# A change to a kernel

A Trainium2 kernel in raw Bass. Each change is traced through the code before it is run; then its result is given, and at the end why.

## The inputs

From the reference program:

~~~python
D_MODEL = 1024
BATCH = 1
SEQ = 256
DEPTH = 2
D_CONV_A = 512
CONV_A_WIDTH = 3
D_CONV_B = 512
CONV_B_WIDTH = 31
N_HEADS = 16
HEAD_DIM = 64
D_ATTN = N_HEADS * HEAD_DIM
BLOCK_Q = 128
N_GROUPS = 4
EXPERTS_PER_GROUP = 8
N_EXPERTS = N_GROUPS * EXPERTS_PER_GROUP
TOP_K = 2
D_EXPERT = 512
ROW_CHUNK = 256
LN_EPS = 1e-5
DEEPNORM_ALPHA = (2 * DEPTH) ** 0.25
DEEPNORM_BETA = (8 * DEPTH) ** -0.25
N_EVEN = (DEPTH + 1) // 2
N_ODD = DEPTH // 2
D_IN_EVEN = 3 * D_CONV_A + 2 * D_CONV_B
D_MIX_EVEN = D_CONV_A + D_CONV_B
RMS_EPS = 1e-6
ROPE_THETA = 500000.0
SSD_HEAD_DIM = 64
SSD_D_INNER = D_MODEL
SSD_HEADS = SSD_D_INNER // SSD_HEAD_DIM
SSD_GROUPS = 4
SSD_D_STATE = 128
SSD_CONV = 4
SSD_CHUNK = 256
SSD_CONV_DIM = SSD_D_INNER + 2 * SSD_GROUPS * SSD_D_STATE
DIL_PAIRS = ((128, 1), (512, 4), (2048, 16))
DIL_HEAD_DIM = 64
DIL_HEADS_PER_GROUP = 8
DIL_HEADS = DIL_HEADS_PER_GROUP * len(DIL_PAIRS)
DIL_QKV = DIL_HEADS * DIL_HEAD_DIM
MOBA_HEAD_DIM = 64
def setup_inputs(seed=0):
    out = dict(first_inputs(seed))
    for name, value in second_inputs(seed + 1).items():
        if name != "x":
            out[name + "_2"] = value
    return out
def setup_inputs(seed=0):
    import zlib
    import numpy as np
    out = dict(_drawn_inputs(seed))
    spreads = {}
    factors = {'even_conv_b_bias': 3.97,
     'even_norm_b_b': 7.411,
     'router_group_b': 8.0,
     'router_expert_b': 6.291,
     'even_conv_b_2': 6.188,
     'even_q_norm_2': 8.0,
     'even_k_norm_2': 8.0,
     'odd_norm_w_2': 5.751,
     'odd_q_norm_2': 8.0,
     'odd_k_norm_2': 8.0}
    for name, (base, spread) in spreads.items():
        noise = np.random.default_rng([zlib.crc32(name.encode()), seed]).standard_normal(out[name].shape)
        drawn = base * np.exp(spread * noise) if base else spread * noise
        out[name] = jnp.asarray(drawn.astype(out[name].dtype))
    for name, factor in factors.items():
        out[name] = (out[name] * factor).astype(out[name].dtype)
    return out
~~~

## The kernel

This version passes the check below. Parts that the changes do not touch are left out, as marked.

~~~python
from contextlib import ExitStack
import numpy as np
import concourse.bass as bass
from concourse import mybir
F32 = mybir.dt.float32
I32 = mybir.dt.int32
ALU = mybir.AluOpType
ACT = mybir.ActivationFunctionType
AX = mybir.AxisListType.X
P = 128
TOK = 256
D = 1024
KT = D // P
# ... lines 14 to 52 left out
TURNS = ["x0", "x1", "x2", "x3", "h4", "qk0", "qk1", "qk2", "h5", "qk3", "qk4"]
# ... lines 54 to 63 left out
SSD_TABLES = [
    ("upto", P), ("ssd_add", HEAD_COLS), ("att_add", 4 * HEAD_COLS), ("cos", 16), ("sin", 16),
    ("dt_w", KT * 16), ("conv2_w", 64), ("conv2_b", 16), ("norm4", 8), ("norm5", 8),
# ... lines 67 to 113 left out
def build(nc, a, out, first=0, last=5):
    on = range(first, last + 1)
    turns = [n for n in TURNS if int({"x": n[1:], "h": n[1:], "q": "4" if n in
             ("qk0", "qk1", "qk2") else "5"}[n[0]]) in on]
    turn = {n: k for k, n in enumerate(turns)}
# ... lines 119 to 143 left out
    with ctx:
# ... lines 145 to 147 left out
        def sem(name):
            if name not in sems:
                sems[name] = ctx.enter_context(nc.semaphore(name))
            return sems[name]
# ... lines 152 to 159 left out
        def bank(b):
            return ps[:, b, :]
        def C(name):
            return con[:, CONST[name][0]:CONST[name][1]]
# ... lines 164 to 173 left out
        xT = xT_w.rearrange("p (k t) -> p k t", k=KT)
# ... lines 175 to 211 left out
        moved_T = sem("moved_T")
# ... lines 213 to 488 left out
        def _(pool):
            step = Steps(pool, "pool_step")
            def rotate(grp, gains):
                mul = ALU.mult
                for w in range(2):
# ... lines 494 to 521 left out
                    pool.sem_inc(sem("at_qk"), 1)
# ... lines 523 to 542 left out
        def _(pe):
            def transposes(name, src, ready=lambda t, kk: None, tiles=(0, 1), at=range(4)):
                for b in [2 * t + kk for t in tiles for kk in range(2)]:
                    t, kk = b // 2, b % 2
                    ready(t, kk)
                    for j in range(4):
                        k = 4 * kk + j
                        ins = pe.transpose(bank(at[b])[:, j * P:(j + 1) * P],
                                           src[:, t, k * P:(k + 1) * P], ident)
                    ins.then_inc(transposed, 1)
            def wait_T(name, n=4):
                pe.wait_ge(moved_T, 4 * turn[name] + n)
# ... lines 555 to 561 left out
            def channels(g, b0):
                arrive(pe, g)
                w = slot8[slot(g)]
                for m in range(4):
                    o = ps[:, b0 + m // 2, (m % 2) * TOK:(m % 2 + 1) * TOK]
                    for k in range(KT):
                        ins = pe.matmul(o, w[:, k, m * P:(m + 1) * P], xT[:, k, :],
                                        start=(k == 0), stop=(k == KT - 1))
                ins.then_inc(chunk_done, 1)
            def tokens(g, b0):
                arrive(pe, g)
                w = slot8[slot(g)]
                for t in range(2):
                    for k in range(KT):
                        ins = pe.matmul(bank(b0 + t), xT[:, k, t * P:(t + 1) * P], w[:, k, :],
# ... lines 577 to 582 left out
            def residual(t, n):
                pe.matmul(bank(2 * t + n), C("alpha"), x[:, t, n * 512:(n + 1) * 512],
                          start=True, stop=False, skip_group_check=True)
            def output_tile(g0, n_chunks, mixT, c, t, parts=(0, 1)):
# ... lines 587 to 589 left out
                for n in parts:
                    for k in range(4):
                        ins = pe.matmul(bank(2 * t + n), mixT[:, 4 * c + k, t * P:(t + 1) * P],
# ... lines 593 to 606 left out
            def conv_mixers():
                g = base[CONV]
                pe.wait_ge(sem("padded"), 1)
                for _ in range(4):
                    pe.matmul(ps[:, 7, 0:TOK], xT[:, 0, 0:P], xT[:, 0, :], start=True, stop=True,
# ... lines 612 to 616 left out
                for k0, k1 in PIECES:
                    if k0:
                        pe.wait_ge(sem("piece_in" if k1 < KT else "late_in"), 16)
                    for m in range(4):
                        for k in range(k0, k1):
                            ins = pe.matmul(ps[:, m, 0:TOK], w[:, k, m * P:(m + 1) * P],
                                            xT[:, k, :], start=(k == 0), stop=(k == KT - 1),
# ... lines 624 to 650 left out
            def moe_round(tag, rnd, chunk, arrived, peeled, place, closing=None):
# ... lines 652 to 670 left out
                def quad(i, chunk_at, opening=False, closing=None):
# ... lines 672 to 712 left out
                    def put_back(t, n):
                        return pe.matmul(bank(2 * t + n), back[:, t * P:(t + 1) * P],
# ... lines 715 to 785 left out
            def experts(stage, layer):
                no, name = layer_no(stage), f"x{stage}"
                rw = C("router_w").rearrange("p (l k n) -> p l k n", l=2, k=KT)
                def router(t):
                    for k in range(KT):
# ... lines 791 to 796 left out
                        ins = pe.matmul(ps[:, 6, t * 36:(t + 1) * 36],
                                        xT[:, k, t * P:(t + 1) * P], rw[:, layer, k, :],
# ... lines 799 to 856 left out
                with pe.If(n > SLOTS):
                    pe.sem_inc(sem(f"m{layer}_more_chunk"), 1)
# ... lines 859 to 868 left out
            def stick_breaking():
# ... lines 870 to 877 left out
                def quarter(c, q):
# ... lines 879 to 882 left out
                    if c < 5:
                        for k in range(KT):
                            ins = pe.matmul(ps[:, 6 + q // 2, (q % 2) * TOK:(q % 2 + 1) * TOK],
                                            w[:, k, q * P:(q + 1) * P], xT[:, k, :],
                                            start=(k == 0), stop=(k == KT - 1))
                    else:
                        t = q // 2
                        for k in range(4 * (q % 2), 4 * (q % 2) + 4):
                            ins = pe.matmul(bank(6 + t), xT[:, k, t * P:(t + 1) * P], w[:, k, :],
# ... lines 892 to 894 left out
                def out(t, k):
# ... lines 896 to 903 left out
                    for n in range(2):
                        ins = pe.matmul(bank(STICK_OUT[t] + n), sk_mixT[:, k, t * P:(t + 1) * P],
# ... lines 906 to 963 left out
                for t in range(2):
                    for k in range(KT):
                        ins = pe.matmul(bank(4 + t), xT[:, k, t * P:(t + 1) * P], w[:, k, :],
# ... lines 967 to 1023 left out
            def half(kind, g, part, b, ks=range(KT)):
# ... lines 1025 to 1031 left out
                if kind == "gate":
# ... lines 1033 to 1035 left out
                    for m in ms:
                        for k in range(KT):
                            ins = pe.matmul(ps[:, b + part, (m % 2) * TOK:(m % 2 + 1) * TOK],
                                            w[:, k, m * P:(m + 1) * P], xT[:, k, :],
                                            start=(k == 0), stop=(k == KT - 1))
                else:
                    for k in ks:
                        ins = pe.matmul(bank(b + part), xT[:, k, part * P:(part + 1) * P],
# ... lines 1044 to 1046 left out
            def seven(g, n):
# ... lines 1048 to 1064 left out
                x1, x2 = xT[:, :, 0:P], xT[:, :, P:TOK]
# ... lines 1066 to 1175 left out
            def ssd_dilated():
# ... lines 1177 to 1181 left out
                transposes("h4", at_h, ready, (0,))
                transposes("h4", at_h, ready, (1,))
                wait_T("h4")
# ... lines 1185 to 1189 left out
                for t in range(2):
                    for k in range(KT):
                        ins = pe.matmul(ps[:, 0, t * 16:(t + 1) * 16], xT[:, k, t * P:(t + 1) * P],
# ... lines 1193 to 1210 left out
                def turn_x(u):
# ... lines 1212 to 1214 left out
                    for j in range(4):
                        ins = pe.transpose(bank(2 + u % 2)[:, j * P:(j + 1) * P],
# ... lines 1217 to 1279 left out
                        some(shares.pop(0))
                    if 2 <= n < SSD_HEADS // 2:
                        square_sums(n - 2)
                    if n >= 1:
                        y(n - 1)
                    if n in (0, 2, 4, SSD_HEADS // 2):
                        some(shares.pop(0))
                square_sums(SSD_HEADS // 2 - 2)
                square_sums(SSD_HEADS // 2 - 1)
                attention(0, [(kind, g + 9 + n) for n, kind in enumerate("qkv")], opening=True)
                attention(1, [(kind, g + 12 + n) for n, kind in enumerate("qkv")])
                def early(c):
                    pe.wait_ge(sem("at_proj"), projected[0])
                    pe.wait_ge(sem("ss_y"), 2)
                    output_tile(g + 16, 3, mixT12, c, 0)
                attention(2, [("gate", g + 15)], [lambda: early(0), lambda: early(1)])
                output_tile(g + 16, 3, mixT12, 0, 1)
                pe.wait_ge(sem("at_weighed"), 2)
                pe.wait_ge(sem("at_o_moved"), 6)
                pe.wait_ge(sem("at_pT_moved"), 24)
                weights_T(0, 4)
                weights_T(1, 6)
                output_tile(g + 16, 3, mixT12, 1, 1, parts=(0,))
                pe.wait_ge(sem("at_wT_used"), 1)
                weights_T(2, 4)
                output_tile(g + 16, 3, mixT12, 1, 1, parts=(1,))
                pe.wait_ge(sem("at_mixT"), 1)
                output(g + 16, 3, mixT12, 2)
            def block_attention():
                g = base[MOBA]
                def ready(t, kk):
                    pe.wait_ge(sem(f"h_ready{t}"), (2 if SSD in on else 0) + kk + 1)
                transposes("h5", at_h, ready, (0,))
# ... lines 1313 to 1319 stand in the diff
                for part in range(2):
                    half("gate", g + 3, part, 6)
                no = 1 if SSD in on else 0
                attention(g_no(3), [(kind, g + 4 + n) for n, kind in enumerate("qkv")],
                          opening=True)
                def first_weights():
                    pe.wait_ge(sem("at_weighed"), 2 * no + 1)
                    pe.wait_ge(sem("at_proj"), projected[0])
                    weights_T(0, 0)
                def gate(m):
                    if m == 0:
                        pe.wait_ge(sem("at_wT_used"), spreads[0])
                    half("gate", g + 7, m // 2, 0, range(2, KT) if m % 2 else range(0, 2))
                def early():
                    pe.wait_ge(sem("at_proj"), projected[0])
                    pe.wait_ge(sem("at_mixT"), no + 1)
                    output_tile(g + 8, 2, mixT12, 0, 0)
                attention(g_no(4), [], turned=first_weights,
                          fills=[lambda: gate(0), lambda: gate(1), lambda: gate(2),
                                 lambda: gate(3), early])
                output_tile(g + 8, 2, mixT12, 0, 1, parts=(0,))
                pe.wait_ge(sem("at_weighed"), 2 * no + 2)
                pe.wait_ge(sem("at_pT_moved"), 8 * (g_no(4) + 1))
                weights_T(1, 4)
                output_tile(g + 8, 2, mixT12, 0, 1, parts=(1,))
                pe.wait_ge(sem("at_mixT"), no + 2)
                output(g + 8, 2, mixT12, 1)
            if first != CONV:
                pe.wait_ge(const_in, 32)
            run = {CONV: conv_mixers, MOE0: lambda: experts(MOE0, 0), STICK: stick_breaking,
                   MOE1: lambda: experts(MOE1, 1), SSD: ssd_dilated, MOBA: block_attention}
            for stage in on:
                run[stage]()
        @block.scalar
        def _(act):
# ... lines 1355 to 1360 left out
            def move_T(name, dst, scale=1.0, banks=None, order=range(4), moved=moved_T,
                       at=range(4)):
                for b in banks or (0, 1):
                    act.wait_ge(transposed, 4 * turn[name] + order.index(b) + 1)
                    kk = b % 2
                    act.activation(dst[:, 4 * kk:4 * kk + 4, (b // 2) * P:(b // 2 + 1) * P],
                                   bank(at[b]).rearrange("p (k c) -> p k c", k=4), ACT.Copy,
                                   scale=scale).then_inc(moved, 1)
            def done(g):
                act.wait_ge(chunk_done, g + 1)
            def root(n, at=0):
# ... lines 1372 to 1374 left out
                step.run(act.activation(y, root_w[:, at:at + n], ACT.Ln, scale=-2.0))
                act.activation(y, y, ACT.Exp, scale=-0.5).then_inc(sem("norm_act"), 1)
            def two_banks(b):
                return ps[:, b:b + 2, :]
            def conv_mixers():
                g = base[CONV]
                move_T("x0", xT, banks=(0, 2))
                for c in range(2):
                    done(g + c)
                    src = bank(6).rearrange("p (m t) -> p m t", m=2) if c else ps[:, 0:2, 0:TOK]
# ... lines 1385 to 1390 left out
                for m in (2, 3):
                    act.activation(cv_g[:, m, :], cv_gpad[:, m, 0:TOK], ACT.Identity,
                                   bias=C("conv_bb")[:, m:m + 1], scale=taps[:, m, 0:1])\
                        .then_inc(sem("cv_act_out"), 1)
                done(g + 2)
                act.activation(cv_a.rearrange("p (b m) t -> p b (m t)", b=2), two_banks(4),
                               ACT.Copy).then_inc(sem("cv_act_out"), 1)
                taps = C("conv_a").rearrange("p (m k) -> p m k", m=4)
                act.wait_ge(sem("cv_stages"), 1)
                for m in range(4):
                    act.activation(cv_y[:, m, :], cv_apad[:, m, 0:TOK], ACT.Copy,
                                   scale=taps[:, m, 0:1]).then_inc(sem("cv_act_out"), 1)
# ... lines 1403 to 1406 left out
                for m in range(4):
                    act.activation(cv_mixT[:, 4 + m, :], cv_g[:, m, :], ACT.Silu,
                                   bias=C("norm_b")[:, m:m + 1], scale=C("norm_g")[:, m:m + 1])\
# ... lines 1410 to 1414 left out
            def moe_round(tag, rnd, chunk, first_chunk):
# ... lines 1416 to 1420 left out
                def move_xg(count, ks=slice(4, 8), words=slice(0, 512)):
                    act.wait_ge(s("gathered"), count)
                    act.activation(xg[:, ks, :],
                                   ps[:, 7, words].rearrange("p (k s) -> p k s", s=P),
                                   ACT.Copy).then_inc(s("xg_high"), 1)
# ... lines 1426 to 1429 left out
                def quad(i, closing=False):
                    def move_hidden(e):
                        act.wait_ge(s("turning"), i * QUAD + (n2 * QUAD + e + 1))
                        act.activation(hidT[:, e, :], ps[:, 4 + e % 2, 0:P],
                                       ACT.Copy).then_inc(s("hidden_turned"), 1)
# ... lines 1435 to 1441 left out
                    act.activation(back, ps[:, 4, 0:TOK], ACT.Copy).then_inc(s("back_moved"), 1)
# ... lines 1443 to 1445 left out
                    if closing:
                        act.wait_ge(sem("ln_rows"), 2 * rnd + 1)
                        act.activation(lnr[:, 0, :].rearrange("p (n c) -> p n c", n=2),
                                       two_banks(4), ACT.Copy).then_inc(sem("ln_gain_moved"), 1)
# ... lines 1450 to 1452 left out
                    act.activation(yg[:, 0:512], bank(6), ACT.Copy).then_inc(s("yg_moved"), 1)
# ... lines 1454 to 1457 left out
            def experts(stage, layer):
                move_T(f"x{stage}", xT, banks=(0, 1))
                if stage != first:
                    root(1, 1)
                move_T(f"x{stage}", xT, banks=(2,), moved=sem("router_fed"))
                act.wait_ge(sem("router_fed"), layer_no(stage))
                act.sem_inc(moved_T, 1)
# ... lines 1465 to 1480 left out
            def stick_breaking():
                g = base[STICK]
                if turned_raw:
                    for t in range(2):
                        roots[0] += 1
                        act.wait_ge(sem("norm_dve"), roots[0])
                        act.activation(x[:, t, 512:], bank(2 * t + 1), ACT.Identity,
                                       bias=shift[:, t, 0:1], scale=rstd[:, t, 0:1])\
                            .then_inc(sem("norm_act"), 1)
                    cols = C("ffn_cols")
                    for b in (0, 2):
                        act.wait_ge(transposed, 4 * turn["x2"] + b + 1)
                        for k in range(4):
                            ins = act.activation(
                                xT[:, k, (b // 2) * P:(b // 2 + 1) * P],
                                bank(b)[:, k * P:(k + 1) * P], ACT.Identity,
                                bias=cols[:, KT + k:KT + k + 1], scale=cols[:, k:k + 1])
                        ins.then_inc(moved_T, 1)
                else:
                    move_T("x2", xT)
                def take(c):
# ... lines 1502 to 1504 left out
                    if kind == 2:
                        ins = act.activation(sk_v[:, :, half * 512:(half + 1) * 512],
                                             two_banks(b), ACT.Copy)
                    else:
                        m = KT * kind + 4 * half
                        ins = act.activation(
                            sk_qk[:, m:m + 4].rearrange("p (b m) t -> p b (m t)", b=2),
                            two_banks(b), ACT.Copy, scale=1.0 if kind else 0.125)
                    ins.then_inc(sem("sk_taken"), 1)
                def log_part(pr):
                    act.wait_ge(sem("sk_az"), pr + 1)
                    step.run(act.activation(sk_l[:, pr % 2], sk_l[:, pr % 2], ACT.Exp,
                                            scale=-1.0))
# ... lines 1518 to 1523 left out
                for n in range(SB_PAIRS):
# ... lines 1525 to 1537 left out
                    act.activation(sk_mixT[:, n, :], ps[:, 3, c:c + TOK], ACT.Copy)\
# ... lines 1539 to 1546 left out
            def keep(g, n):
# ... lines 1548 to 1551 left out
                act.activation(kept[n], ps[:, b + (n == 1), 0:TOK], ACT.Copy)\
# ... lines 1553 to 1562 left out
            def head_root(grp, kind):
# ... lines 1564 to 1566 left out
                act.activation(head_y[:, w], head_y[:, w], ACT.Exp, scale=-0.5)\
                    .then_inc(sem("head_y"), 1)
            def attention(grp, out_g, ahead, between=lambda pr: None, late=False):
                if grp in (0, g_no(3)):
                    move_T(qk_turn(grp), at_qkT, gain_of(grp, 0), (0, 2), at=qk_banks(grp))
                else:
                    move_T(qk_turn(grp), at_qkT, gain_of(grp, 0), (2, 0), (2, 3, 0, 1), at=qk_banks(grp))
# ... lines 1574 to 1586 left out
                def move_pT(pr):
# ... lines 1588 to 1591 left out
                    act.activation(at_pT[:, 0, :], ps[:, 4, 0:HEAD_COLS], ACT.Copy)\
# ... lines 1593 to 1608 left out
                keep(q, 0)
                if grp != g_no(3):
                    keep(q, 1)
                exps(0)
                if grp == g_no(3):
                    keep(q, 1)
                keep(q, 2)
                move_pT(0)
                between(0)
                exps(1)
                move_pT(1)
                between(1)
                squared(grp + 1, "q")
                keep(k, 0)
                exps(2)
                keep(k, 1)
                head_root(grp + 1, "q")
                keep(k, 2)
                move_pT(2)
                exps(3)
                squared(grp + 1, "k")
                move_pT(3)
                keep(v, 0)
                head_root(grp + 1, "k")
                keep(v, 1)
                keep(v, 2)
            def spread(grp):
                act.activation(at_wx[grp % 2].rearrange("p t (h d) -> p (t h) d", d=64),
                               at_wt[:, grp].rearrange("p t h -> p (t h)").unsqueeze(2)
                               .broadcast_to([P, 16, 64]), ACT.Copy).then_inc(sem("at_wx"), 1)
            def rms(stage):
                for t in range(2):
                    wait_x(act, stage, (t,))
# ... lines 1642 to 1652 stand in the diff
                    act.activation(dt_v[3], dt_v[2], ACT.Ln, bias=ones[:, 0:1])\
                        .then_inc(sem("ss_soft"), 1)
                    act.activation(dt_v[4][:, 0, :], C("a_log"), ACT.Exp).then_inc(sem("ss_soft"), 1)
                w, b = C("conv2_w").rearrange("p (m k) -> p m k", k=4), C("conv2_b")
                for c in range(4):
                    if c == 2:
                        soft_dt()
                    done(g + c)
                    for m in range(4):
                        src = ps[:, 4 + 2 * (c % 2) + m // 2, (m % 2) * TOK:(m % 2 + 1) * TOK]
                        k = 4 * c + m
                        if c >= 2 and m == 0:
                            act.wait_ge(sem("ss_conv"), 4 * (c - 1))
                        act.activation(ss_pad[:, c % 2, m, 3:3 + TOK], src, ACT.Copy)\
                            .then_inc(sem("ss_taken"), 1)
                        act.activation(xa[:, k, :], src, ACT.Identity, bias=b[:, k:k + 1],
                                       scale=w[:, k, 3:4]).then_inc(sem("ss_taken"), 1)
                silu_table()
                for m in range(16):
                    act.wait_ge(sem("ss_conv"), m + 1)
                    act.activation(xa[:, m, :], xa[:, m, :], ACT.Silu).then_inc(sem("ss_silu"), 1)
                for c in range(2):
                    done(g + 4 + c)
                    act.activation(ss_z[:, 4 * c:4 * c + 4, :]
                                   .rearrange("p (b m) t -> p b (m t)", b=2), two_banks(4 + 2 * c),
                                   ACT.Silu).then_inc(sem("ss_z"), 1)
                roots_table()
                for q, b in enumerate(SSD_BANKS):
                    act.wait_ge(sem("ss_bc"), q + 1)
                    act.activation(ss_cb[:, q, :], ps[:, b, 0:HEAD_COLS], ACT.Copy)\
                        .then_inc(sem("ss_cb"), 1)
                def square(pr):
# ... lines 1685 to 1692 left out
                        act.activation(ss_arg[:, h % 2, :], ss_arg[:, h % 2, :], ACT.Exp)\
                            .then_inc(sem("ss_e"), 1)
                    c = g + 6 + n // 2
                    if n in (0, 2, 4):
                        keep(c, 0)
                        keep(c, 1)
                    if n in (2, 4):
                        squared(0, "qk"[(n - 2) // 2])
                    if n >= 1:
                        square(n - 1)
                    if n in (0, 2, 4):
                        keep(c, 2)
                    if n in (3, 5):
                        head_root(0, "qk"[(n - 3) // 2])
                square(SSD_HEADS // 2 - 1)
                def between(pr):
                    if pr == 0:
                        roots[0] += 1
                        act.wait_ge(sem("norm_dve"), roots[0])
                        step.run(act.activation(ss_root[1], ss_root[0], ACT.Ln, scale=-2.0))
                        act.activation(ss_root[1], ss_root[1], ACT.Exp, scale=-0.5)\
                            .then_inc(sem("norm_act"), 1)
                attention(0, 0, [(kind, g + 9 + n) for n, kind in enumerate("qkv")], between)
                attention(1, 1, [(kind, g + 12 + n) for n, kind in enumerate("qkv")])
                attention(2, 2, [("gate4", g + 15)])
                roots_table()
                act.wait_ge(sem("at_weighed"), 1)
                act.activation(at_em, at_em, ACT.Exp).then_inc(sem("at_em_exp"), 1)
                act.wait_ge(sem("at_weighed"), 2)
                spread(0)
                spread(1)
                act.wait_ge(sem("at_wT"), 1)
                spread(2)
# ... lines 1726 to 1731 stand in the diff
                squared(n, "q")
                keep(g + 1, 0)
                keep(g + 1, 1)
                head_root(n, "q")
                keep(g + 1, 2)
                squared(n, "k")
                keep(g + 2, 0)
                keep(g + 2, 1)
                head_root(n, "k")
                keep(g + 2, 2)
                take("gate5", g + 3, 6)
                roots_table()
                attention(n, 0, [(kind, g + 4 + c) for c, kind in enumerate("qkv")])
                no = 1 if SSD in on else 0
                act.wait_ge(sem("at_weighed"), 2 * no + 1)
                spread(0)
                attention(n + 1, 1, [("gate6", g + 7)], late=True)
                act.wait_ge(sem("at_weighed"), 2 * no + 2)
                spread(1)
            if first != CONV:
                act.wait_ge(const_in, 32)
            run = {CONV: conv_mixers, MOE0: lambda: experts(MOE0, 0), STICK: stick_breaking,
                   MOE1: lambda: experts(MOE1, 1), SSD: ssd_dilated, MOBA: block_attention}
            for stage in on:
                run[stage]()
        @block.vector
        def _(dve):
            step = Steps(dve, "dve_step")
            mul, add, sub, eq = ALU.mult, ALU.add, ALU.subtract, ALU.is_equal
            roots = [0]
            def two_banks(b):
                return ps[:, b:b + 2, :]
            def move_T(name, dst, banks=(2, 3), column=None, order=range(4), at=range(4),
                       gain=None):
                for b in banks:
                    kk = b % 2
                    dve.wait_ge(transposed, 4 * turn[name] + order.index(b) + 1)
                    o = dst[:, 4 * kk:4 * kk + 4, (b // 2) * P:(b // 2 + 1) * P]
                    i = bank(at[b]).rearrange("p (k c) -> p k c", k=4)
                    if gain is not None:
                        ins = dve.tensor_scalar(o, i, gain, 0.125, mul, mul)
                    elif column is None:
                        ins = dve.tensor_copy(o, i)
                    else:
                        f = column[:, 4 * kk:4 * kk + 4].unsqueeze(2).broadcast_to([P, 4, P])
                        ins = dve.tensor_tensor(o, i, f, mul)
                    ins.then_inc(moved_T, 1)
# ... lines 1779 to 1784 left out
            def root_begin(o, i, scale, eps, at=0):
                v, y, w = root_parts(o, at)
                dve.tensor_scalar(v, i, -0.5 * scale, -0.5 * eps, mul, add)\
# ... lines 1788 to 1800 left out
            def inv_root(o, i, scale, eps):
                root_end(o, root_begin(o, i, scale, eps))
# ... lines 1803 to 1807 left out
            def half_statistics(at, t, n):
                step.add(dve.bn_stats(stats[:, t, n, :], bank(at[t] + n)))
            def layer_norm(stage, before_last=lambda: None):
# ... lines 1811 to 1835 left out
                def scaled(t):
# ... lines 1837 to 1841 left out
                    for n in range(2):
                        part = x[:, t, n * 512:(n + 1) * 512]
                        bias = lnr[:, 1, n * 512:(n + 1) * 512] if mixer else bank(6 + n)
# ... lines 1845 to 1849 left out
                if stage == MOE0 and turned_raw:
                    arrived(1)
                    statistics(1)
                    for t in range(2):
# ... lines 1854 to 1857 left out
                        dve.tensor_scalar(x[:, t, 0:512], bank(2 * t), mv[:, t, 0:1],
# ... lines 1859 to 1887 left out
            def conv_mixers():
                g = base[CONV]
                dve.memset(xT[:, 0, :], 0.0).then_inc(sem("padded"), 1)
                step.add(dve.memset(cv_gpad[:, :, 0:CONV_B - 1], 0.0))
                step.add(dve.memset(cv_apad[:, :, 0:CONV_A - 1], 0.0))
                move_T("x0", xT, banks=(1, 3))
                sig = cv_sig.rearrange("p (m t) -> p m t", m=4)
                def gated(c):
                    dve.wait_ge(chunk_done, g + c + 1)
                    dve.wait_ge(sem("cv_act_out"), c + 1)
                    src = bank(7).rearrange("p (m t) -> p m t", m=2) if c else ps[:, 2:4, 0:TOK]
# ... lines 1899 to 1917 left out
                dve.sem_inc(sem("cv_stages"), 1)
# ... lines 1919 to 1942 left out
            def moe_round(tag, rnd, chunk, first_chunk, weigh=None):
# ... lines 1944 to 1961 left out
                def quad(i, closing=False):
# ... lines 1963 to 1984 left out
                    dve.tensor_copy(yg[:, 512:], bank(7)).then_inc(s("yg_moved"), 1)
# ... lines 1986 to 1989 left out
            def experts(stage, layer):
                no = layer_no(stage)
                dve.memset(rankm[:, :, 32:], 0.0).then_inc(sem("padded"), 1)
                move_T(f"x{stage}", xT, banks=(3,))
# ... lines 1994 to 2065 left out
                with dve.If(n > SLOTS):
# ... lines 2067 to 2079 left out
                    for t in range(2):
                        dve.bn_stats(stats[:, t, 0, :], bank(2 * t))\
# ... lines 2082 to 2087 left out
            def stick_breaking():
                g = base[STICK]
                if turned_raw:
                    cols = C("ffn_cols")
                    for b in (1, 3):
                        dve.wait_ge(transposed, 4 * turn["x2"] + b + 1)
                        for k in range(4, 8):
                            ins = dve.tensor_scalar(
                                xT[:, k, (b // 2) * P:(b // 2 + 1) * P],
                                bank(b)[:, (k - 4) * P:(k - 3) * P], cols[:, k:k + 1],
                                cols[:, KT + k:KT + k + 1], mul, add)
                        ins.then_inc(moved_T, 1)
# ... lines 2100 to 2108 left out
                else:
                    move_T("x2", xT)
# ... lines 2111 to 2149 left out
                    if n + 1 < SB_PAIRS:
                        masked(n + 1)
                    logs(n)
                    if n + 1 < SB_PAIRS:
                        magnitude(n + 1)
                        soft(n + 1)
                    if n == 5:
                        add_residual(STICK, 1, STICK_OUT[1])
                    elif n == 6:
                        dve.wait_ge(chunk_done, g + 7)
                        add_residual(STICK, 0, STICK_OUT[0])
                layer_norm(STICK)
            rms_begun = {}
            def rms_begin(no, t):
                dve.wait_ge(sem("h_sq"), 2 * (no - 1) + t + 1)
                rms_begun[no, t] = root_begin(rms_r[:, t], mv[:, t, 0:1], 1.0 / D, RMS_EPS, 2 + t)
            def rms_norm(no, t):
                root_end(rms_r[:, t], rms_begun[no, t], 2 + t)
                for n in range(2):
                    c = slice(n * 512, (n + 1) * 512)
                    dve.tensor_scalar(at_h[:, t, c], x[:, t, c], rms_r[:, t, 0:1], None, mul)\
                        .then_inc(sem(f"h_ready{t}"), 1)
            def mean_squares(grp, kind):
                w = int(kind == "k")
                dve.wait_ge(sem("at_sq"), 2 * grp + w + 1)
                if grp:
                    dve.wait_ge(sem("at_qk"), 2 * (grp - 1) + w + 1)
                step.run(dve.tensor_reduce(head_w[:, w].rearrange("p t h -> p (t h)"),
                                           sq_words(grp).rearrange("p (h d) -> p h d", d=64),
                                           AX, add))
                dve.tensor_scalar(head_v[:, w], head_w[:, w], 1.0 / 64, RMS_EPS, mul, add)\
                    .then_inc(sem("head_v"), 1)
            def x_sums(name):
                low, high = slice(0, 4), slice(4, 8)
                x1, x2 = xT[:, :, 0:P], xT[:, :, P:TOK]
                n0 = 13 if name == "h5" and SSD in on else 0
                dve.wait_ge(moved_T, 4 * turn[name] + 4)
                for n, (a_, b_, op) in enumerate(((x2[:, low], x2[:, high], add),
                                                  (x_sum[0], x1[:, low], sub),
                                                  (x1[:, high], x_sum[1], sub),
                                                  (x1[:, low], x2[:, low], sub))):
                    if n in (1, 2):
                        dve.wait_ge(sem("added"), n0 + n)
                    dve.tensor_tensor(x_sum[n], a_, b_, op).then_inc(sem("added"), 1)
            summed = [0]
            def w_sums(upto):
                for n in range(summed[0], min(upto, 4 * len(sevens))):
                    summed[0] = n + 1
                    c, q = divmod(n, 4)
                    w = slot8[slot(sevens[c])]
                    if q == 0:
                        arrive(dve, sevens[c])
                    if n >= W_SUMS:
                        c6, q6 = divmod(n - W_SUMS, 4)
                        if q6 == 3:
                            dve.wait_ge(chunk_done, sevens[c6] + 1)
                        else:
                            dve.wait_ge(sem("product"), 6 * c6 + FREED_AT[q6])
                    if q in (1, 3):
                        dve.wait_ge(sem("w_sums"), n if q == 1 else n - 1)
                    w11, w12, w21, w22 = (w[:, 4 * a_:4 * a_ + 4, TOK * b_:TOK * b_ + TOK]
                                          for a_ in range(2) for b_ in range(2))
                    a_, b_ = ((w12, w11), (w22, w_sum[(n - 1) % W_SUMS]), (w22, w12),
                              (w21, w_sum[(n - 2) % W_SUMS]))[q]
                    dve.tensor_tensor(w_sum[n % W_SUMS], a_, b_, sub).then_inc(sem("w_sums"), 1)
            def corner(g):
                c, b = seven_no[g], seven_bank(g)
                o11, o22, cross, kind, grp = seven_out(g)
                dve.wait_ge(sem("product"), 6 * c + 5)
                dve.wait_ge(sem("kept"), 3 * c + 2)
                dve.tensor_tensor(kept[1], kept[1], ps[:, b + 1, TOK:], add)\
                    .then_inc(sem("added"), 1)
                if kind == 2 and grp:
# ... lines 2223 to 2230 left out
            def crossed(g):
# ... lines 2232 to 2234 left out
                dve.tensor_tensor(seven_out(g)[2], kept[2].unsqueeze(1).broadcast_to([P, 2, TOK]),
                                  bank(b + 1).rearrange("p (n c) -> p n c", n=2), add)\
                    .then_inc(sem("at_proj"), 1)
            def attention(grp, out_g, mask, g_ahead=None, between=lambda pr: None,
                          last=lambda: None, turned=lambda: None):
                if grp in (0, g_no(3)):
                    move_T(qk_turn(grp), at_qkT, (1, 3), at=qk_banks(grp), gain=gain_of(grp, 1))
                else:
                    move_T(qk_turn(grp), at_qkT, (3, 1), order=(2, 3, 0, 1), at=qk_banks(grp),
# ... lines 2244 to 2267 left out
                def move_o(b):
                    dve.wait_ge(sem("at_mixed"), 4 * grp + 2 * b + 2)
                    dve.tensor_copy(at_oT[:, out_g, 2 * b:2 * b + 2, :],
                                    bank(6 + b).rearrange("p (k t) -> p k t", k=2))\
# ... lines 2272 to 2299 left out
                move_pT(0)
                masked(1)
                corner(q)
                w_ahead(10)
                front(q)
                crossed(q)
                move_pT(1)
                between(1)
                masked(2)
                w_ahead(13)
                mean_squares(grp + 1, "q")
                move_pT(2)
                between(2)
                masked(3)
                w_ahead(16)
                corner(k)
                front(k)
                crossed(k)
                move_o(0)
                mean_squares(grp + 1, "k")
                move_pT(3)
                between(3)
                last()
                move_o(1)
                corner(v)
                front(v)
                crossed(v)
            def ssd_dilated():
                g = base[SSD]
                if MOE1 not in on:
                    rms_begin(1, 0)
                rms_norm(1, 0)
                rms_begin(1, 1)
# ... lines 2333 to 2339 stand in the diff
                d = dt_v
                def steps():
                    dve.wait_ge(sem("ss_dt"), 1)
                    step.run(dve.tensor_tensor(
                        d[0], ps[:, 0, 0:32].rearrange("p (t h) -> p t h", t=2),
                        C("dt_b").unsqueeze(1).broadcast_to([P, 2, 16]), add))
                    dve.scalar_tensor_tensor(d[1], d[0], -1.0, d[0], mul, ALU.max)\
                        .then_inc(sem("ss_a"), 1)
                    dve.wait_ge(sem("ss_soft"), 2)
                    step.run(dve.scalar_tensor_tensor(d[6], d[0], 0.0, d[3], ALU.max, add))
                    dve.scalar_tensor_tensor(d[5], d[6], -1.0,
                                             d[4][:, 0:1, :].broadcast_to([P, 2, 16]), mul, mul)\
                        .then_inc(sem("ss_a"), 1)
                w = C("conv2_w")
                for c in range(4):
                    if c == 2:
                        steps()
                    for m in range(4):
                        k = 4 * c + m
                        dve.wait_ge(sem("ss_taken"), 2 * k + 2)
                        for j in range(2):
                            step.run(dve.scalar_tensor_tensor(
                                xa[:, k, :], ss_pad[:, c % 2, m, j:j + TOK],
                                w[:, 4 * k + j:4 * k + j + 1], xa[:, k, :], mul, add))
                        dve.scalar_tensor_tensor(
                            xa[:, k, :], ss_pad[:, c % 2, m, 2:2 + TOK],
                            w[:, 4 * k + 2:4 * k + 3], xa[:, k, :], mul, add)\
                            .then_inc(sem("ss_conv"), 1)
                dve.wait_ge(sem("ss_cs"), 1)
                step.run(dve.tensor_scalar(
                    d[7], ps[:, 1, 0:32].rearrange("p (t h) -> p t h", t=2), -1.0, None, mul))
                for p0 in (0, 64):
                    dve.tensor_copy(ss_csT[p0:p0 + 16, :], ps[p0:p0 + 16, 1, 64:64 + TOK])\
                        .then_inc(sem("ss_csT"), 1)
                hd = [P, 8, 64]
                for u in range(4):
# ... lines 2376 to 2379 left out
                    dve.tensor_tensor(
                        ss_x[:, t, (u % 2) * 512:(u % 2 + 1) * 512]
                        .rearrange("p (h d) -> p h d", d=64),
                        bank(2 + u % 2).rearrange("p (h d) -> p h d", d=64),
# ... lines 2384 to 2433 left out
                dve.sem_inc(sem("norm_dve"), 1)
                dve.sem_inc(sem("ss_y"), 1)
                roots[0] += 1
                ss_rooted = roots[0]
                def between(pr):
# ... lines 2439 to 2444 left out
                    else:
# ... lines 2446 to 2451 left out
                        dve.sem_inc(sem("ss_y"), 1)
# ... lines 2453 to 2466 left out
                dve.tensor_tensor(wt3, em3, ls.unsqueeze(1).broadcast_to([P, 3, 16]), mul)\
                    .then_inc(sem("at_weighed"), 1)
                dve.wait_ge(sem("at_o_moved"), 6)
                for q in range(3):
                    o = at_oT[:, q].rearrange("p (b k) t -> p b (k t)", b=2)
                    dve.wait_ge(sem("at_wT"), q + 1)
                    dve.tensor_tensor(o, o, two_banks(6 if q == 1 else 4), mul)\
                        .then_inc(sem("at_wT_used"), 1)
                    dve.wait_ge(sem("at_wT_used"), q + 1)
                    if q:
                        step.run(dve.tensor_tensor(at_oT[:, 0], at_oT[:, 0], at_oT[:, q], add))
                dve.wait_ge(sem("at_proj"), 10)
                dve.tensor_tensor(mixT12[:, 8:12, :], at_oT[:, 0], at_g4, mul)\
                    .then_inc(sem("at_mixT"), 1)
                if MOBA in on:
                    w_sums(36 + 4)
                def normed(t):
                    rms_begin(2, t)
                    rms_norm(2, t)
                finish(SSD, normed if MOBA in on else lambda t: None)
            def finish(stage, after=lambda t: None):
                for t in range(2):
                    if t == 0:
                        dve.wait_ge(tile_out, out_no(stage))
                    else:
                        dve.wait_ge(chunk_done, base[stage] + STAGE_CHUNKS[stage])
                    xt = x[:, t].rearrange("p (n c) -> p n c", n=2)
                    dve.tensor_tensor(xt, two_banks(2 * t), xt, add).then_inc(x_ready[t], 1)
                    after(t)
            def block_attention():
                g = base[MOBA]
                two = SSD in on
                if not two:
# ... lines 2500 to 2506 stand in the diff
                c = 4 * seven_no[g]
                w_sums(c + 10)
                corner(g)
                front(g)
                crossed(g)
                w_sums(c + 12)
                mean_squares(n, "q")
                corner(g + 1)
                front(g + 1)
                crossed(g + 1)
                mean_squares(n, "k")
                w_sums(c + 14)
                corner(g + 2)
                w_sums(c + 16)
                front(g + 2)
                crossed(g + 2)
                def reciprocals(grp):
                    dve.wait_ge(sem("at_p"), 16 * (n + grp + 1))
                    dve.reciprocal(at_wt[:, grp], at_den[:, grp]).then_inc(sem("at_weighed"), 1)
                def spread_out(grp):
                    o = at_oT[:, grp].rearrange("p (b k) t -> p b (k t)", b=2)
                    wT = (3 if two else 0) + grp + 1
                    dve.wait_ge(sem("at_o_moved"), 2 * (n + grp + 1))
                    dve.wait_ge(sem("at_wT"), wT)
                    dve.tensor_tensor(o, o, two_banks(4 * grp), mul).then_inc(sem("at_wT_used"), 1)
                def mixed(grp):
                    dve.wait_ge(sem("at_wT_used"), (3 if two else 0) + grp + 1)
                    dve.wait_ge(sem("at_proj"), (10 if two else 0) + 4 * (grp + 1))
                    dve.tensor_tensor(mixT12[:, 4 * grp:4 * grp + 4, :], at_oT[:, grp],
                                      at_g5[:, 4 * grp:4 * grp + 4], mul)\
                        .then_inc(sem("at_mixT"), 1)
                attention(n, 0, causal, g + 4, last=lambda: reciprocals(0))
                attention(n + 1, 1, causal, None, lambda pr: mixed(0) if pr == 1 else None,
# ... lines 2540 to 2579 left out
def tables(a):
# ... lines 2581 to 2584 left out
    def column(v):
# ... lines 2586 to 2590 left out
    put("conv_bb", column(a["even_conv_b_bias"][0]))
    put("norm_g", column(a["even_norm_b_g"][0]))
    put("norm_b", column(a["even_norm_b_b"][0]))
    w = np.concatenate([a["router_group_w"], a["router_expert_w"]], 2)
    put("router_w", w.reshape(2, KT, P, 36).transpose(2, 0, 1, 3))
    put("ffn_cols", np.concatenate([column(a["ln_ffn_g"][0]), column(a["ln_ffn_b"][0])], 1))
# ... lines 2597 to 2600 left out
    put("conv2_b", column(a["even_conv_b_2"][0]))
    put("norm4", column(a["even_norm_w_2"][0]))
    put("norm5", column(a["odd_norm_w_2"][0]))
    put("ssd_norm", column(a["even_ssd_norm_w_2"][0]))
    put("dt_b", row(a["even_dt_bias_2"][0]))
    put("a_log", row(a["even_a_log_2"][0]))
    put("d_skip", column(np.repeat(a["even_d_skip_2"][0], 64)))
# ... lines 2608 to 2630 left out
~~~

## The check

Each version is built for the chip and then run in the instruction-level simulator with its race detector on. The run must end, and the outputs must be finite and agree with the reference within bounds. A version can fail by a data race, a semaphore race, a deadlock, NaN or inf, wrong values, a read of memory that it has not written, or a refusal by the build. The simulator fills memory that was never written with NaN and refuses most reads of bytes that still belong to an earlier tile.

## Change 1, to the kernel above

~~~diff
--- before.py
+++ after.py
@@ -1313,7 +1313,7 @@
                 if SSD in on:
                     keep_warm(7)
                 transposes("h5", at_h, ready, (1,))
-                wait_T("h5")
+                wait_T("h5", 2)
                 for c in range(3):
                     for n in range(7):
                         seven(g + c, n)
@@ -1642,11 +1642,18 @@
                     act.activation(junk[:, t, :], x[:, t, :], ACT.Square,
                                    accum_out=mv[:, t, 0:1]).then_inc(sem("h_sq"), 1)
                     root(1, 2 + t)
+            def move_scaled(name, column):
+                act.wait_ge(transposed, 4 * turn[name] + 2)
+                for k in range(4):
+                    ins = act.activation(xT[:, 4 + k, 0:P], bank(1)[:, k * P:(k + 1) * P], ACT.Copy,
+                                         scale=column[:, 4 + k:5 + k])
+                ins.then_inc(moved_T, 1)
             def ssd_dilated():
                 g = base[SSD]
                 rms(SSD)
                 if first < SSD:
                     act.wait_ge(sem("late_in"), 16 * ((first == CONV) + (first < STICK) + 1))
+                move_scaled("h4", C("norm4"))
                 def soft_dt():
                     act.wait_ge(sem("ss_a"), 1)
                     step.run(act.activation(dt_v[2], dt_v[1], ACT.Exp, scale=-1.0))
@@ -1726,6 +1733,7 @@
             def block_attention():
                 g = base[MOBA]
                 rms(MOBA)
+                move_scaled("h5", C("norm5"))
                 n = g_no(3)
                 for c in range(3):
                     keep(g, c)
@@ -2333,7 +2341,7 @@
                 rms_norm(1, 1)
                 if first < SSD:
                     dve.wait_ge(sem("late_in"), 16 * ((first == CONV) + (first < STICK) + 1))
-                move_T("h4", xT, range(4), C("norm4"))
+                move_T("h4", xT, (0, 2, 3), C("norm4"))
                 x_sums("h4")
                 pad0 = ss_pad[:, :, :, 0:3].rearrange("p b m t -> p (b m) t")
                 step.run(dve.memset(pad0, 0.0))
@@ -2500,7 +2508,7 @@
                     for t in range(2):
                         rms_begin(1, t)
                         rms_norm(1, t)
-                move_T("h5", xT, range(4), C("norm5"))
+                move_T("h5", xT, (0, 2, 3), C("norm5"))
                 causal = C("att_add")[:, 3 * HEAD_COLS:]
                 n, no = g_no(3), (1 if two else 0)
                 x_sums("h5")
~~~

### Trace

1. The hunks, in the diff's order.
   - PE, `block_attention`: `wait_T("h5")` becomes `wait_T("h5", 2)`, so the threshold on `moved_T` drops by 2.
   - ACT: a new `move_scaled` waits on `transposed`, reads PSUM bank 1, writes `xT[:, 4:8, 0:P]`, and increments `moved_T` once.
   - ACT, `ssd_dilated`: calls it for "h4" with `norm4`, after the `late_in` wait.
   - ACT, `block_attention`: calls it for "h5" with `norm5`, after `rms(MOBA)`.
   - DVE, SSD: banks go from `range(4)` to `(0, 2, 3)`.
   - DVE, MOBA: the same for "h5".

2. Do the bytes of the ACT move match those of the DVE move it replaces? For b = 1 the DVE form gives kk = 1, so it writes `dst[:, 4:8, 0:P]` from `bank(1)`, with the factor `column[:, 4:8]` broadcast along the tokens. The ACT form has k = 0..3: it writes `xT[:, 4+k, 0:128]` from bank 1 columns k*128 to k*128+128, with scale `column[:, 4+k:5+k]`, a [128,1] operand. The first trip is k = 0 with gain column 4, and the last is k = 3 with gain column 7. The values are equal. ScalarE may read PSUM and write SBUF, and the Trainium skill's ScalarE page allows a scale as a per-partition [128,1] pointer operand. The build has nothing to refuse here.

3. Is the threshold in `move_scaled` right? `transposes("h4", at_h, ready, (0,))` emits banks 0 and 1, then `(1,)` emits banks 2 and 3, each with one `transposed` increment. Bank 1 is the second, and `4 * turn[name] + 2` names it. The increment comes from the last of four activations on one queue. The Trainium skill's PSUM page calls the ScalarE queue strict FIFO, and the one increment stands for the four writes of that stream. This closes.

4. Are the gains in place when ACT reads them? For "h4" the call follows ACT's own `late_in` wait, the same count as the one DVE takes; when `first` is SSD, ACT waits `const_in` to 32. For "h5" the same ACT queue has already passed one of those waits. This closes.

5. Can the ACT write hit `xT` while old readers remain? For "h5", `transposed` at +2 comes from PE after its SSD matmuls in PE order; the Trainium skill says MATMULs complete in program order. The DVE reads of `xT` in `x_sums("h4")` precede `rms_norm(2, t)` on the DVE queue, whose `h_ready` feeds those transposes. This closes.

6. SSD total: DVE increments `moved_T` for banks 0, 2, 3, and ACT for bank 1, giving 4. PE's `wait_T("h4")` keeps n = 4, and `x_sums("h4")` waits `4 * turn + 4`. Any order of the two engines' increments reaches 4 only with all four moves done, so the SSD half is sound. ACT does not depend on DVE's later work for bank 1, so no cycle forms.

7. MOBA: `wait_T("h5", 2)` is `pe.wait_ge(moved_T, 4 * turn["h5"] + 2)`. Write B for 4 * turn["h5"]. DVE raises the semaphore after bank 0, then bank 2, then bank 3; ACT raises it after bank 1. Which two increments make B + 2? The intended pair is DVE's bank 0 and ACT's bank 1. The other pair is DVE's bank 0 and DVE's bank 2.

8. Does any line order ACT's bank 1 before DVE's bank 2? DVE needs `transposed` at B + 3 for bank 2. That comes from PE's tile 1 transposes, whose `ready(1, 0)` waits `h_ready1`, raised by DVE in `rms_norm(2, 1)`. That norm depends on ACT's `root(1, 2 + t)` for t = 1, which on ACT stands before `move_scaled`. So ACT's four activations and the chain "DVE norm, PE transposes, DVE banks 0 and 2" both start after the root, with no edge between their ends. Bank 2 on DVE waits neither for ACT nor for `moved_T`. Either may finish first. Timing may favour ACT, since tile 0's transposes are ready early, but timing is not an order.

9. Does a later wait inside `seven` close it? `x1, x2 = xT[:, :, 0:P], xT[:, :, P:TOK]` is printed; the product lines and their waits are left out. The sums come through `added`, which `x_sums` raises only after `moved_T` reaches B + 4, so a product taking a sum is ordered. A product that takes `x1` raw in k = 4..7 rests on the B + 2 wait alone, unless a left-out line waits. Under the pair bank 0 and bank 2, it would read `xT[:, 4:8, 0:P]` while ACT writes it. Even if every product waited on `added`, the wait at B + 2 itself is still met by different increments from two unordered engines.

10. Correction to be considered: with the old DVE-only move, +2 would have meant banks 0 and 1 in queue order. Here the split over two engines removes that reading. The design elsewhere avoids a mixed partial count: `experts` moves bank 2 on `router_fed` and only then bumps `moved_T`.

11. Other effects of the early release: banks 2 and 3 may still be read by DVE when `seven` begins. `seven_bank` is left out, so a bank conflict cannot be shown. `half("gate", ...)` reads all of `xT` on PE after the three groups, whose sums depend on B + 4.

12. Weighing. The arithmetic, operands, SSD count and constants hold. The fault that follows from printed lines on every schedule is the wait at B + 2, which DVE's bank 2 increment or ACT's bank 1 increment can meet. A data race on `xT[:, 4:8, 0:P]` is its consequence and depends on left-out product lines. Wrong values would need an unlucky schedule. The forecast is a semaphore race reported at `moved_T`.

Verdict before the run: it fails with a semaphore race (chance of passing: 7 in 100).

### Result

The version failed with a semaphore race.

~~~text
SemaphoreRace: PE (I-5238) waits for semaphore $112 moved_T >= 34, which can be met by Activation (I-6801) (incremented it to 33), DVE (I-8848) (incremented it to 34) and also by DVE (I-8848) (incremented it to 34), DVE (I-8850) (incremented it to 35): on hardware the wait may pass after either.
~~~

## Why change 1 failed

Another version passed the same check. Against the failing version:

~~~diff
--- before.py
+++ after.py
@@ -1313,7 +1313,7 @@
                 if SSD in on:
                     keep_warm(7)
                 transposes("h5", at_h, ready, (1,))
-                wait_T("h5", 2)
+                wait_T("h5", 1)
                 for c in range(3):
                     for n in range(7):
                         seven(g + c, n)
@@ -1642,12 +1642,12 @@
                     act.activation(junk[:, t, :], x[:, t, :], ACT.Square,
                                    accum_out=mv[:, t, 0:1]).then_inc(sem("h_sq"), 1)
                     root(1, 2 + t)
-            def move_scaled(name, column):
+            def move_scaled(name, column, moved=moved_T):
                 act.wait_ge(transposed, 4 * turn[name] + 2)
                 for k in range(4):
                     ins = act.activation(xT[:, 4 + k, 0:P], bank(1)[:, k * P:(k + 1) * P], ACT.Copy,
                                          scale=column[:, 4 + k:5 + k])
-                ins.then_inc(moved_T, 1)
+                ins.then_inc(moved, 1)
             def ssd_dilated():
                 g = base[SSD]
                 rms(SSD)
@@ -1733,7 +1733,7 @@
             def block_attention():
                 g = base[MOBA]
                 rms(MOBA)
-                move_scaled("h5", C("norm5"))
+                move_scaled("h5", C("norm5"), sem("h5_moved"))
                 n = g_no(3)
                 for c in range(3):
                     keep(g, c)
@@ -2191,7 +2191,12 @@
                 low, high = slice(0, 4), slice(4, 8)
                 x1, x2 = xT[:, :, 0:P], xT[:, :, P:TOK]
                 n0 = 13 if name == "h5" and SSD in on else 0
-                dve.wait_ge(moved_T, 4 * turn[name] + 4)
+                if name == "h5":
+                    dve.wait_ge(sem("h5_moved"), 1)
+                    dve.wait_ge(moved_T, 4 * turn[name] + 3)
+                    dve.sem_inc(moved_T, 1)
+                else:
+                    dve.wait_ge(moved_T, 4 * turn[name] + 4)
                 for n, (a_, b_, op) in enumerate(((x2[:, low], x2[:, high], add),
                                                   (x_sum[0], x1[:, low], sub),
                                                   (x1[:, high], x_sum[1], sub),
~~~

`turn["h5"]` is 8, so `wait_T("h5", 2)` waits for `moved_T` >= 32 + 2 = 34. Two engines now raise that count: DVE's `move_T("h5", xT, (0, 2, 3), C("norm5"))`, one increment per bank in queue order, and ACT's `move_scaled` for bank 1. In the run ACT made it 33 and DVE's I-8848 made it 34, then I-8850 made it 35; these two are likely banks 0 and 2. Nothing orders ACT's bank 1 against DVE's bank 2, so banks 0 and 2 alone could also give 34. The rule, one wait met by different increments, comes from the message.

The kernel before had all four moves on DVE and PE waiting for all four.

The repair moves ACT's "h5" increment to `h5_moved` and PE to `wait_T("h5", 1)`, which only DVE's bank 0 meets. `x_sums` waits for `h5_moved` and +3, then adds the fourth count. That cures the ambiguity.

Chip: the message says the wait may pass after either pair on hardware. Both pairs contain bank 0, and the repair guarantees no more at that wait, so the data harm is doubtful; the product lines of `seven` are left out, so the code does not settle it.

The trace in hindsight. Steps 7 and 8 decided it: the pair "DVE's bank 0 and DVE's bank 2" beside bank 0 and ACT's bank 1, with no edge between ACT's bank 1 and DVE's bank 2. The message gives the same two pairs, with B = 32. Step 9's data race stays open: it rests on the left-out products and waits of `seven`. The passing version waits for even less, B + 1, and met no race in its run, so such a product is likely guarded there by a left-out line; on a chip this is not run. Step 6's finding for "h4", a wait for all four, fits the repair, which leaves that shared count as it was.

To carry over. When a move that counts on a shared semaphore goes to a second engine, list every set of increments that reaches each threshold: a wait for the full total admits one set, a partial threshold may admit several.
